# Fused transformer block: gated linear attention, product-key experts, feed-forward, retention, Fourier mixing

A Trainium2 kernel in raw Bass, and a series of changes to it. Each change is traced through the code, then its result is given.

Weight chunks stream through four `RAW` slots on the sync queue. For each chunk outside the `ada` group, which `split_index` leaves out, the scalar engine makes a rounded part `WH` and the vector engine the remainder `WL`, and the tensor engine forms each product with such a chunk from three matmuls into PSUM. The scalar and vector engines empty the banks and do the norms, gates, top-k searches and decays, while GpSimd fills constants, builds one-hot rows and loads tables. Every order between engines is a hand-written semaphore: `landed`, `hi_ready`, `lo_ready` and `chunk_done` run the weight pipeline, `ring_evac` frees banks 0 to 3 where the phases use them as a ring, and named semaphores such as `p_ready` or `qk_ready` tie the engines inside each phase. In loops, `at(first, step, it)` raises the threshold by a fixed step each round.

## The inputs

The reference program's inputs, by name, type and shape:

~~~text
x: float32 [1, 256, 1024]
norm1_g: float32 [1, 1024]
w_in: float32 [1, 1024, 5136]
w_gate_up: float32 [1, 16, 512]
b_gate: float32 [1, 512]
gla_norm_g: float32 [1, 512]
sgu_ln_g: float32 [1, 512]
sgu_ln_b: float32 [1, 512]
sgu_w: float32 [1, 4, 128, 128]
sgu_b: float32 [1, 4, 128]
w_branch_a: float32 [1, 512, 1024]
w_branch_b: float32 [1, 512, 1024]
w_out: float32 [1, 1024, 1024]
norm2_g: float32 [1, 1024]
peer_wq: float32 [1, 1024, 2048]
peer_k1: float32 [1, 128, 128]
peer_k2: float32 [1, 128, 128]
peer_u: float32 [1, 16384, 1024]
peer_v: float32 [1, 16384, 1024]
final_g: float32 [1024]
c_2: float32 [1, 1024]
ctx_2: float32 [1, 256, 1024]
c_ctx_2: float32 [1024]
w_ada_2: float32 [1, 1024, 9216]
b_ada_2: float32 [1, 9216]
norm_ffn1_2: float32 [1, 1024]
w13_ffn1_2: float32 [1, 1024, 5632]
w2_ffn1_2: float32 [1, 2816, 1024]
norm_mix_2: float32 [1, 1024]
w_in_2: float32 [1, 1024, 9216]
decay_fwd_2: float32 [1, 4]
decay_bwd_2: float32 [1, 4]
ret_gn_w_2: float32 [1, 2048]
p_ret_2: float32 [1, 2048, 1024]
p_four_2: float32 [1, 1024, 1024]
w_out_2: float32 [1, 1024, 1024]
norm_ffn2_2: float32 [1, 1024]
w13_ffn2_2: float32 [1, 1024, 5632]
w2_ffn2_2: float32 [1, 2816, 1024]
norm_final_2: float32 [1024]
~~~

## The kernel

This version passes the check below. Parts that the changes do not touch are left out, as marked.

~~~python
import concourse.bass as bass
from concourse import mybir
from contextlib import ExitStack
F32 = mybir.dt.float32
F32R = mybir.dt.float32r
U32 = mybir.dt.uint32
ACT = mybir.ActivationFunctionType
ALU = mybir.AluOpType
AXX = mybir.AxisListType.X
P = 128
D = 1024
KB = D // P
T = 256
TT = T // P
EPS = 1e-6
HEADS = 4
CHUNK = 64
NCK = T // CHUNK
TAU = 16.0
PEER_HEADS, TOPK, NKEYS = 8, 16, 128
SLOTS = PEER_HEADS * TOPK
NEG = -3.0e38
FF = 2816 // P
RH, RV = 4, 512
N_MOD = 9
MODB = N_MOD * KB
ORDER = [
# ... lines 28 to 47 left out
NCH = _n
COLS = {}
# ... lines 50 to 54 left out
NCOLS = _n
def at(first, step, it):
    return first if it is None else it * step + first
class Tally:
    def __init__(self, eng, sem, spacer=None):
        self.eng, self.sem, self.spacer, self.n, self.it, self.per = eng, sem, spacer, 0, None, 0
    def link(self, ins):
        self.n += 1
        ins.then_inc(self.sem, 1)
        self.eng.wait_ge(self.sem, at(self.n, self.per, self.it))
    def apart(self):
        self.eng.sem_inc(self.spacer, 1)
    def begin(self, it, per):
        self.it, self.per, self.start = it, per, self.n
    def end(self, rounds):
        assert self.n - self.start == self.per, (self.n - self.start, self.per)
        self.n = self.start + self.per * rounds
        self.it, self.per = None, 0
class Sems(dict):
    def __init__(self, nc, ctx):
        self.nc, self.ctx = nc, ctx
    def __missing__(self, name):
        self[name] = self.ctx.enter_context(self.nc.semaphore(name))
        return self[name]
def build(nc, a, out):
    ctx = ExitStack()
    with ctx:
# ... lines 82 to 92 left out
        RAW = sb("RAW", [P, 4, 1024], 0)
        WH = sb("WH", [P, 4, 1024], dt=F32R)
        WL = sb("WL", [P, 4, 1024], dt=F32R)
        H = sb("H", [P, KB, T])
        XH = sb("XH", [P, KB, T], dt=F32R)
        XL = sb("XL", [P, KB, T], dt=F32R)
        AH = sb("AH", [P, 2, T], dt=F32R)
        AL = sb("AL", [P, 2, T], dt=F32R)
        REG = place[0]
        G = sb("G", [P, NKEYS, T])
        CL = sb("CL", [P, NCOLS])
        MOD = sb("MOD", [P, MODB, 2])
        SCG = sb("SCG", [P, 3, KB, 2])
        GH = sb("GH", [P, 2, KB, 2])
        ONES = sb("ONES", [P, P])
        ZR = sb("ZR", [P, P])
        EPSC = sb("EPSC", [P, 1])
        LGD = sb("LGD", [P, 4, 8])
        CS = sb("CS", [P, KB, 2])
        assert base + place[0] <= nc.sbuf_usable_end
        PROJ = sb("PROJ", [P, 28, T], REG)
        KT = sb("KT", [P, TT, 512])
        VT = sb("VT", [P, TT, 512])
        SV = sb("SV", [P, TT, 512])
        ALR = sb("ALR", [32, T])
        WA2 = sb("WA2", [17, 512])
        LG1 = sb("LG1", [P, TT, 512])
        LOGA = sb("LOGA", [P, TT, 512])
        EXS = sb("EXS", [P, TT, 512])
        ST = sb("ST", [P, NCK, HEADS * P])
        DEC = sb("DEC", [P, HEADS, NCK])
        OG = sb("OG", [P, HEADS, T])
# ... lines 125 to 127 left out
        RMS = sb("RMS", [P, T])
        UM = sb("UM", [P, P])
        BONES = sb("BONES", [P, 2])
        WST = sb("WST", [P, 4, P])
        BS = sb("BS", [1, 512])
        LNG = sb("LNG", [P, 512])
        LNB = sb("LNB", [P, 512])
        ST6 = sb("ST6", [P, TT, 6])
        MV = sb("MV", [P, TT, 2])
        TMPM = sb("TMPM", [P, 2, T])
        MG = sb("MG", [P, KB, T])
        IDENT = sb("IDENT", [P, P])
        K12T = sb("K12T", [P, 2, P])
        QT = sb("QT", [P, 4, T])
        assert place[0] <= REG + 131072
        MH = sb("MH", [P, KB, T], REG + 28672, dt=F32R)
        ML = sb("ML", [P, KB, T], dt=F32R)
        SC = sb("SC", [P, 16, TT, NKEYS], REG)
        STG = sb("STG", [P, 2, TT, NKEYS])
# ... lines 147 to 149 left out
        CAND = sb("CAND", [P, TT, TOPK, TOPK], REG + 28672)
        CAND2 = sb("CAND2", [P, TT, TOPK, TOPK])
        CV = sb("CV", [P, TT, TOPK])
        CI = sb("CI", [P, TT, TOPK], dt=U32)
        VAL = sb("VAL", [P, TT, PEER_HEADS, TOPK])
        CIU = sb("CIU", [P, TT, PEER_HEADS, TOPK], dt=U32)
        IAU = sb("IAU", [P, 2, TT, PEER_HEADS, TOPK], dt=U32)
        IAF = sb("IAF", [P, 2, TT, PEER_HEADS, TOPK])
        IF = sb("IF", [P, 2, TT, PEER_HEADS, TOPK])
        EQ = sb("EQ", [P, PEER_HEADS, TOPK, TOPK])
        SEL = sb("SEL", [P, 3, TT, PEER_HEADS, TOPK])
        GSUM = sb("GSUM", [P, TT, PEER_HEADS])
        IOTA16 = sb("IOTA16", [P, TOPK])
        assert place[0] <= REG + 65536
        SLT = sb("SLT", [P, 3, T], 16384)
        IOTA = sb("IOTA", [P, P])
        OJ = sb("OJ", [P, 4, 4, P])
        OI = sb("OI", [P, 4, 4, P])
        SJ = sb("SJ", [P, 4, 4])
        HX = sb("HX", [P, KB, 2 * T], 57344)
# ... lines 170 to 172 left out
        HIDH = sb("HIDH", [P, FF, 2 * T], R2, dt=F32R)
        HIDL = sb("HIDL", [P, FF, 2 * T], dt=F32R)
        TA = sb("TA", [P, 2, 2 * T])
        HT = sb("HT", [P, 2, 2 * T])
        TMP16 = sb("TMP16", [P, KB, 2 * T], R2)
        RMS5 = sb("RMS5", [P, 2 * T])
        YRH = sb("YRH", [P, 16, T], R2, dt=F32R)
        YRL = sb("YRL", [P, 16, T], dt=F32R)
        GS = sb("GS", [P, 16, T])
        R3 = place[0]
        QR = sb("QR", [P, 2, T])
        KR = sb("KR", [P, 2, 2 * T])
        VR = sb("VR", [P, 4, RV])
        SG = sb("SG", [P, 4, T])
        EF = sb("EF", [P, 4, T])
        EB = sb("EB", [P, 4, T])
        PT = sb("PT", [P, 4, T])
        ON = sb("ON", [P, TT, RV])
        YT = sb("YT", [P, 4, T])
        RT = sb("RT", [P, 4, T])
        MASK = sb("MASK", [P, 2, 2, T])
        ROPE = sb("ROPE", [P, 2, T])
        assert place[0] <= REG + 131072
        FT = sb("FT", [P, TT, D], R3)
        AB = sb("AB", [P, KB, 2 * T])
        DFTL = sb("DFTL", [P, TT, 2 * T])
        DFTD = sb("DFTD", [P, 2, 2, T])
        YFH = sb("YFH", [P, KB, T], dt=F32R)
        YFL = sb("YFL", [P, KB, T], dt=F32R)
# ... lines 202 to 204 left out
        DIST = sb("DIST", [P, 2, 4, T], 49152)
        IDENT2 = sb("IDENT2", [P, P], 73728)
        OST6 = sb("OST6", [P, TT, 6])
        OMV = sb("OMV", [P, TT, 2])
        assert place[0] <= REG
        ps = ctx.enter_context(nc.psum_tensor("ps", [P, 8, 512], F32))
        def col(name, k):
            return CL[:, COLS[name] + k:COLS[name] + k + 1]
# ... lines 213 to 221 left out
        ADA, ADA_END = C0["ada"], C0["ada"] + MODB
        def split_index(c):
            return c if c < ADA else c - MODB
        U_ALR, U_FEAT = 0, 1
        U_BRANCH = U_FEAT + 28
        U_WOUT = U_BRANCH + 8
        U_WQ = U_WOUT + 8
        U_GATES = U_WQ + 16
        U_PROJ = U_GATES + 16
        U_WOUT2 = U_PROJ + 8
        U_END = U_WOUT2 + 8
        block = ctx.enter_context(nc.Block())
        @block.sync
        def _(sp):
            def load(slot, c, count=0):
                sp.dma_start(RAW[:, slot, :], a["wstream"][c]).then_inc(landed[slot], 16)
            sp.dma_start(H[:, :, :], a["xT"]).then_inc(s["x_landed"], 16)
            for c in range(4):
                load(c, c)
            for dst, name in ((CL[:, :], "cols"), (WA2[:, :], "wa2b"), (UM[:, :], "umat"),
                              (BONES[:, :], "bones"), (WST[:, :, :], "wsT"), (BS[:, :], "bs"),
                              (LNG[:, :], "lng"), (LNB[:, :], "lnb"), (IDENT[:, :], "ident"),
                              (K12T[:, :, :], "k12T"), (CS[:, :, :], "cT"), (LGD[:, 0, :], "decays")):
                sp.dma_start(dst, a[name]).then_inc(s["const_landed"], 16)
            with sp.Fori(0, 18) as it:
                for j in range(4):
                    sp.wait_ge(lo_ready, at(j + 1, 4, it))
                    load(j, it * 4 + (j + 4))
            sp.wait_ge(lo_ready, 73)
            load(0, 76)
            with sp.Fori(0, MODB // 4) as it:
                for j in range(4):
                    sp.wait_ge(chunk_done, at(74 + j, 4, it))
                    load((77 + j) % 4, it * 4 + (77 + j))
            with sp.Fori(0, (NCH - 149) // 4) as it:
                for j in range(4):
                    sp.wait_ge(lo_ready, at(149 + j - 3 - MODB, 4, it))
                    load((149 + j) % 4, it * 4 + (149 + j))
            sp.wait_ge(s["norm_out"], 7)
            sp.dma_start(out, HX[:, :, 0:T]).then_inc(s["out_written"], 16)
            sp.wait_ge(s["out_written"], 16)
        @block.gpsimd
        def _(pool):
            for n, (dst, value) in enumerate(((ONES, 1.0), (ZR, 0.0), (EPSC, EPS), (ALR, 1.0))):
                pool.memset(dst[:, :], value).then_inc(s["pool_consts"], 1)
                pool.wait_ge(s["pool_consts"], n + 1)
            pool.wait_ge(s["const_landed"], 16 * 12)
            pool.memset(WST[64:128, :, 0:64], 0.0).then_inc(s["pool_consts"], 1)
            pool.wait_ge(ring_evac, U_WOUT)
            pool.iota(IOTA16[:, :], [[1, TOPK]], 0, 0, allow_small_or_imprecise_dtypes=True).then_inc(s["iota_ready"], 1)
            pool.wait_ge(s["iota_ready"], 1)
            pool.wait_ge(chunk_done, ADA)
            pool.iota(IOTA[:, :], [[1, P]], 0, 0, allow_small_or_imprecise_dtypes=True).then_inc(s["iota_ready"], 1)
            pool.wait_ge(s["iota_ready"], 2)
            pool.wait_ge(s["slots_ready"], 1)
            with pool.Fori(0, T // 16) as it:
                for q in range(4):
                    pool.wait_ge(s["onehot_used"], at(q + 1, 4, it))
                    pool.tensor_copy(SJ[:, q, :], SLT[:, 1, bass.ds(it * 16 + 4 * q, 4)]).then_inc(s["sj_ready"], 1)
                    pool.wait_ge(s["sj_ready"], at(q + 1, 4, it))
                    pool.sem_inc(s["pool_spacer"], 1)
                    for t in range(4):
                        ins = pool.tensor_scalar(OJ[:, q, t, :], IOTA[:, :], SJ[:, q, t:t + 1], None, ALU.is_equal)
                    ins.then_inc(s["oj_ready"], 1)
            pool.wait_ge(chunk_done, C0["up1"])
            pool.dma_start(HX[:, :, T:2 * T], a["ctxT"]).then_inc(s["ctx_landed"], 16)
            pool.dma_start(IDENT2[:, :], a["ident"]).then_inc(s["tables_landed"], 16)
            pool.wait_ge(s["norm_out"], 3)
            pool.dma_start(DIST[:, :, :, :], a["dist"]).then_inc(s["tables_landed"], 16)
            pool.wait_ge(chunk_done, C0["heads"])
            pool.dma_start(MASK[:, :, :, :], a["mask"]).then_inc(s["tables_landed"], 16)
            pool.dma_start(ROPE[:, :, :], a["rope"]).then_inc(s["tables_landed"], 16)
            pool.wait_ge(s["yr_ready"], RH)
            pool.dma_start(DFTL[:, :, :], a["dftl"]).then_inc(s["tables_landed"], 16)
            pool.dma_start(DFTD[:, :, :, :], a["dftd"]).then_inc(s["tables_landed"], 16)
        @block.scalar
        def _(act):
            step = Tally(act, s["act_step"])
            def split_hi(c, it=None, n=0):
                slot = c % 4
                act.wait_ge(landed[slot], at(16 * (c // 4 + 1), 4 * n, it))
                if c >= 4:
                    act.wait_ge(chunk_done, at(c - 3, n, it))
                act.activation(WH[:, slot, :], RAW[:, slot, :], ACT.Copy).then_inc(hi_ready, 1)
            def norm(n, src, tmp, rms, xh, shift=None, last=False):
                act.activation(tmp, src, ACT.Square).then_inc(s["norm_sq"], 1)
                act.wait_ge(s["norm_sum"], n + 1)
                act.activation(rms, ps[:, 4, 0:rms.shape[1]], ACT.Sqrt, bias=EPSC[:, 0:1],
                               scale=1.0 / D).then_inc(s["norm_rms"], 1)
                if last:
                    return
                act.wait_ge(s["norm_out"], n + 1)
                if shift is None:
                    act.activation(xh, tmp, ACT.Copy).then_inc(s["norm_hi"], 1)
                    return
                for half in range(rms.shape[1] // T):
                    for k in range(KB):
                        cols = slice(half * T, half * T + T)
                        ins = act.activation(xh[:, k, cols], tmp[:, k, cols], ACT.Identity,
                                             bias=shift(k, half))
                ins.then_inc(s["norm_hi"], 1)
            act.wait_ge(s["x_landed"], 16)
            act.wait_ge(s["pool_consts"], 5)
            norm(0, H[:, :, :], TMP8[:, :, :], RMS[:, :], XH[:, :, :])
            split_hi(0)
# ... lines 327 to 334 left out
            with act.Fori(0, 7) as it:
                for j in range(4):
                    split_hi(C0["feat"] + j + 2, it, 4)
                    act.wait_ge(chunk_done, at(C0["feat"] + j + 1, 4, it))
                    act.activation(PROJ[:, bass.ds(it * 4 + j, 1), :], ps[:, (U_FEAT + j) % 4, 0:T].unsqueeze(1),
                                   ACT.Copy).then_inc(ring_evac, 1)
            act.wait_ge(s["z_ready"], 1)
            step.link(act.activation(LG1[:, :, :], ps[:, 4:6, :], ACT.Abs))
            step.link(act.activation(LG1[:, :, :], LG1[:, :, :], ACT.Exp, scale=-1.0))
            act.activation(LG1[:, :, :], LG1[:, :, :], ACT.Ln, bias=ONES[:, 0:1]).then_inc(s["ln_ready"], 1)
            act.wait_ge(s["suffix_ready"], 1)
            act.activation(EXS[:, :, :], ps[:, 6:8, :], ACT.Exp).then_inc(s["exs_ready"], 1)
            act.activation(DEC[:, :, :], ps[:, 4, 0:16].rearrange("p (h c) -> p h c", h=HEADS),
                           ACT.Exp).then_inc(s["exs_ready"], 1)
            act.wait_ge(ring_evac, U_BRANCH)
            act.activation(PROJ[:, 4:8, :], PROJ[:, 4:8, :], ACT.Silu).then_inc(s["r_ready"], 1)
            act.activation(PROJ[:, 8:12, :], PROJ[:, 8:12, :], ACT.Gelu_apprx_tanh).then_inc(s["su_ready"], 1)
            act.activation(PROJ[:, 12:28, :], PROJ[:, 12:28, :], ACT.Sigmoid).then_inc(s["sig_ready"], 1)
            act.wait_ge(s["sgu_var"], 1)
            act.activation(MV[:, :, 1:2], MV[:, :, 1:2], ACT.Sqrt, bias=EPSC[:, 0:1]).then_inc(s["sgu_std"], 1)
            act.wait_ge(s["o_ready"], 1)
            o_ps = ps[:, 4:6, :].rearrange("p b (h t) -> p (b h) t", t=T)
# ... lines 357 to 375 left out
            def query(c, j, it):
                act.wait_ge(chunk_done, at(c + 1, 4, it))
                act.wait_ge(s["scores_ready"], it * 4)
                act.activation(QT[:, j, :], ps[:, (U_WQ + j) % 4, 0:T], ACT.Copy).then_inc(ring_evac, 1)
            def scores(i, j, it):
                act.wait_ge(s["scores_ready"], at(j + 1, 4, it) if it is not None else i + 1)
                dst = SC[:, bass.ds(it * 4 + j, 1), :, :] if it is not None else SC[:, i:i + 1, :, :]
                act.activation(dst, ps[:, 4 + j, 0:2 * P].rearrange("p (o a k) -> p o a k", o=1, a=TT),
                               ACT.Copy).then_inc(s["sc_ready"], 1)
# ... lines 385 to 408 left out
            act.activation(SLT[:, 0:2, :], ps[:, 4, :].rearrange("p (a t) -> p a t", t=T), ACT.Copy)
            act.activation(SLT[:, 2, :], ps[:, 5, 0:T], ACT.Copy).then_inc(s["slots_ready"], 1)
            act.sem_inc(s["g_ready"], 4)
            with act.Fori(0, T // 16) as it:
# ... lines 413 to 416 left out
            PC = C0["peer"]
# ... lines 418 to 449 left out
            def ffn(n, up, down, width):
                with act.Fori(0, FF // 2) as it:
                    for f in range(2):
                        c = up + 2 * f
                        split_hi(c + 2, it, 4)
                        split_hi(c + 3, it, 4)
                        act.wait_ge(chunk_done, at(c + 1, 4, it))
                        act.activation(TA[:, f, 0:width], ps[:, 2 * f, 0:width],
                                       ACT.Silu).then_inc(s["ffn_silu"], 1)
                        act.wait_ge(s["ffn_prod"], at(n * FF + f + 2, 2, it))
                        act.activation(HIDH[:, bass.ds(it * 2 + f, 1), 0:width], HT[:, f, 0:width].unsqueeze(1),
                                       ACT.Copy).then_inc(s["ffn_hi"], 1)
                with act.Fori(0, 5) as it:
                    for j in range(4):
                        split_hi(down + j + 2, it, 4)
                for c in range(down + 22, min(down + 24, NCH)):
                    split_hi(c)
# ... lines 467 to 474 left out
            HC = C0["heads"]
            act.wait_ge(s["tables_landed"], 64)
            with act.Fori(0, RH) as it:
                act.wait_ge(s["p_ready"], it * 1)
                act.activation(EF[:, :, :], DIST[:, 0, :, :], ACT.Exp, scale=LGD[:, 3, bass.ds(it, 1)]).then_inc(s["decay_exp"], 1)
                act.activation(EB[:, :, :], DIST[:, 1, :, :], ACT.Exp, scale=LGD[:, 3, bass.ds(it + RH, 1)]).then_inc(s["decay_exp"], 1)
                for j in range(4):
                    split_hi(HC + j + 2, it, 12)
                act.wait_ge(chunk_done, at(HC + 4, 12, it))
                act.wait_ge(s["pv_ready"], it * 1)
                act.wait_ge(s["qk_ready"], at(1, 1, it))
                act.activation(KR[:, :, T:2 * T], ps[:, 2:4, T:2 * T], ACT.Copy).then_inc(s["kctx_ready"], 1)
                for j in range(4, 8):
                    split_hi(HC + j + 2, it, 12)
# ... lines 489 to 492 left out
                act.wait_ge(chunk_done, at(HC + 12, 12, it))
                act.wait_ge(s["yt_ready"], it * 1)
                act.activation(SG[:, :, :], ps[:, 2:4, :].rearrange("p b (g t) -> p (b g) t", t=T),
                               ACT.Silu).then_inc(s["sg_ready"], 1)
                act.wait_ge(s["o_var"], at(1, 1, it))
                act.activation(OMV[:, :, 1:2], OMV[:, :, 1:2], ACT.Sqrt, bias=EPSC[:, 0:1]).then_inc(s["o_std"], 1)
                act.wait_ge(s["yt_ready"], at(1, 1, it))
                act.activation(YRH[:, bass.ds(it * 4, 4), :], YT[:, :, :], ACT.Copy).then_inc(s["yr_hi"], 1)
            for c in range(8):
                split_hi(C0["four"] + c + 2)
                if c in (3, 7):
                    n = c // 4
                    act.wait_ge(chunk_done, C0["four"] + c + 1)
                    if n == 0:
                        act.wait_ge(s["yr_ready"], RH)
                    act.activation(FT[:, :, n * 512:n * 512 + 512], ps[:, 4 + 2 * n:6 + 2 * n, :],
                                   ACT.Copy).then_inc(s["ft_ready"], 1)
            with act.Fori(0, 4) as it:
                for j in range(4):
                    split_hi(C0["gates"] + j + 2, it, 4)
                    act.wait_ge(chunk_done, at(C0["gates"] + j + 1, 4, it))
                    act.activation(GS[:, bass.ds(it * 4 + j, 1), :], ps[:, (U_GATES + j) % 4, 0:T].unsqueeze(1),
                                   ACT.Sigmoid).then_inc(ring_evac, 1)
            for n in range(KB):
                act.wait_ge(s["dft_tok"], n + 1)
# ... lines 518 to 526 left out
            with act.Fori(0, 2) as it:
                for j in range(4):
                    split_hi(C0["wout2"] + j + 2, it, 4)
            act.wait_ge(ring_evac, U_END)
            norm(5, HX[:, :, 0:T], TMP16[:, :, 0:T], RMS5[:, 0:T], XH2_8,
                 lambda k, half: MOD[:, 48 + k, half:half + 1])
            ffn(1, C0["up2"], C0["down2"], T)
            act.wait_ge(s["hx_ready"], 2)
            norm(6, HX[:, :, 0:T], TMP16[:, :, 0:T], RMS5[:, 0:T], None, last=True)
        @block.vector
        def _(dve):
            step = Tally(dve, s["dve_step"], s["dve_spacer"])
            def split_lo(c, it=None, n=0):
                slot = c % 4
                dve.wait_ge(hi_ready, at(split_index(c) + 1, n, it))
                dve.tensor_tensor(WL[:, slot, :], RAW[:, slot, :], WH[:, slot, :].bitcast(F32),
                                  ALU.subtract).then_inc(lo_ready, 1)
            def norm(n, src, tmp, rms, xh, xl, gain, shift=None, dst=None):
                dve.wait_ge(s["norm_rms"], n + 1)
                step.link(dve.reciprocal(rms, rms))
                o = tmp if dst is None else dst
                for half in range(rms.shape[1] // T):
                    for k in range(KB):
                        cols = slice(half * T, half * T + T)
                        ins = dve.scalar_tensor_tensor(o[:, k, cols], src[:, k, cols], gain(k, half),
                                                       rms[:, cols], ALU.mult, ALU.mult)
                ins.then_inc(s["norm_out"], 1)
                if dst is not None:
                    return
                dve.wait_ge(s["norm_hi"], n + 1 - (n > 2))
                if shift is None:
                    dve.tensor_tensor(xl, tmp, xh.bitcast(F32), ALU.subtract).then_inc(s["norm_lo"], 1)
                    return
                for half in range(rms.shape[1] // T):
                    for k in range(KB):
                        cols = slice(half * T, half * T + T)
                        ins = dve.scalar_tensor_tensor(xl[:, k, cols], tmp[:, k, cols], shift(k, half),
                                                       xh[:, k, cols].bitcast(F32), ALU.add, ALU.subtract)
                ins.then_inc(s["norm_lo"], 1)
# ... lines 566 to 570 left out
            for c in range(0, 13):
                split_lo(c + 2)
                if c == 0:
                    dve.wait_ge(s["pool_consts"], 5)
                    dve.wait_ge(chunk_done, 1)
                    dve.tensor_copy(ALR[0:16, :], ps[0:16, 0, 0:T]).then_inc(ring_evac, 1)
            with dve.Fori(0, 7) as it:
                for j in range(4):
# ... lines 579 to 636 left out
            with dve.Fori(0, 2) as it:
                step.begin(it, 4)
                for j in range(4):
# ... lines 640 to 642 left out
                    dve.tensor_tensor(TMPM[:, :, :].unsqueeze(2),
                                      ps[:, (U_BRANCH + j) % 4, :].rearrange("p (b o t) -> p b o t", b=2, o=1),
                                      gates, ALU.mult).then_inc(ring_evac, 1)
                    dve.wait_ge(ring_evac, at(U_BRANCH + j + 1, 4, it))
                    step.link(dve.tensor_tensor(MG[:, bass.ds(it * 4 + j, 1), :], TMPM[:, 0:1, :], TMPM[:, 1:2, :],
                                                ALU.add))
# ... lines 649 to 652 left out
            with dve.Fori(0, 2) as it:
                for j in range(4):
# ... lines 655 to 657 left out
                    dve.tensor_tensor(H[:, m, :], ps[:, (U_WOUT + j) % 4, 0:T].unsqueeze(1), H[:, m, :],
                                      ALU.add).then_inc(ring_evac, 1)
            norm(1, H[:, :, :], TMP8[:, :, :], RMS[:, :], XH[:, :, :], XL[:, :, :],
                 lambda k, half: col("norm2", k))
# ... lines 662 to 666 left out
            with dve.Fori(0, PEER_HEADS) as it:
                step.begin(it, 11)
                dve.wait_ge(s["sc_ready"], it * 2 + 2)
                step.link(dve.tensor_copy(STG[:, :, :, :], SC[:, bass.ds(it * 2, 2), :, :]))
                units = [(side, tt) for side in range(2) for tt in range(TT)]
                step.apart()
                for sd, tt in units:
                    ins = dve.max(V16[:, sd, tt, 0:8], STG[:, sd, tt, :])
                step.link(ins)
                step.apart()
                for sd, tt in units:
                    dve.max_index(I16[:, sd, tt, 0:8], V16[:, sd, tt, 0:8], STG[:, sd, tt, :])
                    ins = dve.match_replace(STG2[:, sd, tt, :], V16[:, sd, tt, 0:8], STG[:, sd, tt, :], NEG)
                step.link(ins)
                step.apart()
                for sd, tt in units:
                    ins = dve.max(V16[:, sd, tt, 8:16], STG2[:, sd, tt, :])
                step.link(ins)
                step.apart()
                for sd, tt in units:
                    ins = dve.max_index(I16[:, sd, tt, 8:16], V16[:, sd, tt, 8:16], STG2[:, sd, tt, :])
                for tt in range(TT):
# ... lines 689 to 694 left out
                h = bass.ds(it, 1)
                step.link(dve.tensor_copy(IF[:, :, :, h, :].rearrange("p s t o k -> p (s t) o k"),
                                          I16[:, :, :, :].rearrange("p s t (o k) -> p (s t) o k", o=1)))
                step.apart()
                for tt in range(TT):
                    ins = dve.max(CV[:, tt, 0:8], flat[tt])
                step.link(ins)
                step.apart()
                for tt in range(TT):
                    dve.max_index(CI[:, tt, 0:8], CV[:, tt, 0:8], flat[tt])
                    ins = dve.match_replace(flat2[tt], CV[:, tt, 0:8], flat[tt], NEG)
                step.link(ins)
                step.apart()
                for tt in range(TT):
                    ins = dve.max(CV[:, tt, 8:16], flat2[tt])
                step.link(ins)
                step.apart()
                for tt in range(TT):
                    ins = dve.max_index(CI[:, tt, 8:16], CV[:, tt, 8:16], flat2[tt])
                step.link(ins)
# ... lines 715 to 728 left out
            step.link(dve.tensor_copy(IAF[:, :, :, :, :], IAU[:, :, :, :, :]))
            dve.wait_ge(s["iota_ready"], 1)
            for sd in range(2):
                for tt in range(TT):
# ... lines 733 to 757 left out
            step.link(dve.tensor_scalar(GH[:, 1, :, :], MOD[:, 64:72, :], 0.5, None, ALU.mult))
            dve.wait_ge(s["slots_ready"], 1)
            dve.wait_ge(s["iota_ready"], 2)
            with dve.Fori(0, T // 16) as it:
                for q in range(4):
# ... lines 763 to 768 left out
            PC = C0["peer"]
# ... lines 770 to 802 left out
            def ffn(n, up, down, width, halves):
                with dve.Fori(0, FF // 2) as it:
                    for f in range(2):
# ... lines 806 to 810 left out
                        dve.tensor_tensor(HT[:, f, 0:width], TA[:, f, 0:width], ps[:, 2 * f + 1, 0:width],
                                          ALU.mult).then_inc(s["ffn_prod"], 1)
                        dve.wait_ge(s["ffn_hi"], at(n * FF + f + 1, 2, it))
                        dve.tensor_tensor(HIDL[:, bass.ds(it * 2 + f, 1), 0:width], HT[:, f, 0:width].unsqueeze(1),
# ... lines 815 to 826 left out
                        ins = dve.scalar_tensor_tensor(dst, src, GH[:, n, m, half:half + 1], dst, ALU.mult, ALU.add)
                ins.then_inc(s["hx_ready"], 1)
            dve.wait_ge(s["ctx_landed"], 16)
            dve.sem_inc(s["ffn_prod"], 1)
            norm(3, HX, TMP16, RMS5[:, :], XH2_16, XL2_16,
                 lambda k, half: SCG[:, 0, k, half:half + 1], lambda k, half: MOD[:, k, half:half + 1])
            ffn(0, C0["up1"], C0["down1"], 2 * T, 2)
            norm(4, HX, TMP16, RMS5[:, :], XH2_16, XL2_16,
                 lambda k, half: SCG[:, 1, k, half:half + 1], lambda k, half: MOD[:, 24 + k, half:half + 1])
            HC = C0["heads"]
            dve.wait_ge(s["tables_landed"], 64)
            with dve.Fori(0, RH) as it:
                step.begin(it, 7)
                dve.wait_ge(s["decay_exp"], at(2, 2, it))
                dve.tensor_tensor(EF[:, 0:2, :], EF[:, 0:2, :], MASK[:, 0, :, :], ALU.mult)
# ... lines 842 to 847 left out
                for b, dst in ((0, QR), (2, KR)):
# ... lines 849 to 854 left out
                    if b == 0:
                        step.link(ins)
                ins.then_inc(s["qk_ready"], 1)
                for j in range(4, 8):
                    split_lo(HC + j + 2, it, 12)
# ... lines 860 to 862 left out
                dve.scalar_tensor_tensor(PT[:, :, :], ps[:, 0:2, :].rearrange("p b (g t) -> p (b g) t", t=T),
                                         1.0 / 16.0, EF[:, :, :], ALU.mult, ALU.mult).then_inc(s["p_ready"], 1)
                for j in range(10, 12):
                    split_lo(HC + j + 2, it, 12)
                dve.wait_ge(s["pv_ready"], at(1, 1, it))
                for tt in range(TT):
                    ins = dve.bn_stats(OST6[:, tt, :], ps[:, 4 + tt, :])
                step.link(ins)
                step.apart()
                for tt in range(TT):
                    ins = dve.bn_aggr(OMV[:, tt, :], OST6[:, tt, :])
                ins.then_inc(s["o_var"], 1)
                dve.wait_ge(s["o_std"], at(1, 1, it))
                step.link(dve.reciprocal(OMV[:, :, 1:2], OMV[:, :, 1:2]))
                for tt in range(TT):
                    ins = dve.tensor_scalar(ON[:, tt, :], ps[:, 4 + tt, :], OMV[:, tt, 0:1], OMV[:, tt, 1:2],
                                            ALU.subtract, ALU.mult)
                ins.then_inc(s["on_ready"], 1)
                dve.wait_ge(s["on_turned"], at(1, 1, it))
                dve.wait_ge(s["sg_ready"], at(1, 1, it))
                for v in range(4):
                    gain = CL[:, bass.ds(it * 4 + (COLS["gn"] + v), 1)]
                    ins = dve.scalar_tensor_tensor(YT[:, v, :], ps[:, 6 + v // 2, (v % 2) * T:(v % 2) * T + T],
                                                   gain, SG[:, v, :], ALU.mult, ALU.mult)
                ins.then_inc(s["yt_ready"], 1)
                dve.wait_ge(s["yr_hi"], at(1, 1, it))
                dve.tensor_tensor(YRL[:, bass.ds(it * 4, 4), :], YT[:, :, :],
# ... lines 890 to 899 left out
            with dve.Fori(0, 2) as it:
                step.begin(it, 4)
                for j in range(4):
# ... lines 903 to 906 left out
                    dve.tensor_tensor(TMP2[:, :, :].unsqueeze(2),
                                      ps[:, (U_PROJ + j) % 4, :].rearrange("p (b o t) -> p b o t", b=2, o=1),
                                      gates, ALU.mult).then_inc(ring_evac, 1)
                    dve.wait_ge(ring_evac, at(U_PROJ + j + 1, 4, it))
                    step.link(dve.tensor_tensor(MG2[:, bass.ds(it * 4 + j, 1), :], TMP2[:, 0:1, :], TMP2[:, 1:2, :],
                                                ALU.add))
# ... lines 913 to 916 left out
            with dve.Fori(0, 2) as it:
                for j in range(4):
# ... lines 919 to 921 left out
                    dve.scalar_tensor_tensor(HX[:, m, 0:T], ps[:, (U_WOUT2 + j) % 4, 0:T].unsqueeze(1),
                                             MOD[:, bass.ds(it * 4 + (40 + j), 1), 0], HX[:, m, 0:T],
                                             ALU.mult, ALU.add).then_inc(ring_evac, 1)
            norm(5, HX, TMP16, RMS5[:, 0:T], XH2_8, XL2_8,
                 lambda k, half: SCG[:, 2, k, half:half + 1], lambda k, half: MOD[:, 48 + k, half:half + 1])
# ... lines 927 to 929 left out
        def _(pe):
            def split_ready(c, it=None, n=0):
                pe.wait_ge(lo_ready, at(split_index(c) + 1, n, it))
            def bank_free(u, it=None, n=4):
                if u >= 4:
                    pe.wait_ge(ring_evac, at(u - 3, n, it))
            def product(dst, wh, wl, xh, xl, start, stop, check=True):
                pe.matmul(dst, wh, xh, start=start, stop=False, skip_group_check=not check)
                pe.matmul(dst, wh, xl, start=False, stop=False, skip_group_check=not check)
                return pe.matmul(dst, wl, xh, start=False, stop=stop, skip_group_check=not check)
            def feature_chunk(c, dst, xh, xl, it=None, n=0, k0=0, start=True, stop=True, inc=True):
                split_ready(c, it, n)
                slot = c % 4
                for k in range(KB):
                    w = slice(k * P, k * P + P)
                    ins = product(dst, WH[:, slot, w], WL[:, slot, w], xh[:, k0 + k, :], xl[:, k0 + k, :],
                                  start and k == 0, stop and k == KB - 1)
                ins.then_inc(chunk_done, 1)
            def token_chunk(c, part, bank, tiles, xh, xl, it=None, n=0):
                split_ready(c, it, n)
                slot = c % 4
                for kk in range(2):
                    k = 2 * part + kk
                    w = slice(kk * 512, kk * 512 + 512)
                    for tt in range(tiles):
                        t = slice(tt * P, tt * P + P)
                        dst = ps[:, bank + tt, :]
                        pe.matmul(dst, xh[:, k, t], WH[:, slot, w], start=(k == 0), stop=False)
                        pe.matmul(dst, xl[:, k, t], WH[:, slot, w], start=False, stop=False)
                        ins = pe.matmul(dst, xh[:, k, t], WL[:, slot, w], start=False, stop=(k == KB - 1))
                ins.then_inc(chunk_done, 1)
            def norm_sum(n, tmp, width):
                pe.wait_ge(s["norm_sq"], n + 1)
                for k in range(KB):
                    ins = pe.matmul(ps[:, 4, 0:width], ONES[:, :], tmp[:, k, 0:width], start=(k == 0), stop=(k == KB - 1))
                ins.then_inc(s["norm_sum"], 1)
            pe.wait_ge(s["pool_consts"], 5)
            norm_sum(0, TMP8, T)
            pe.wait_ge(s["norm_lo"], 1)
            feature_chunk(0, ps[:, 0, 0:T], XH, XL)
            for c in range(1, 13):
                n, part = divmod(c - 1, 4)
                if n == 2 and part == 0:
                    pe.wait_ge(s["tok_ready"], 1)
                token_chunk(c, part, 4 + 2 * (n % 2), TT, XH, XL)
            pe.wait_ge(ring_evac, 1)
            with pe.Fori(0, 7) as it:
                for j in range(4):
                    pe.wait_ge(ring_evac, it * 4 + max(j - 2, 0))
                    feature_chunk(C0["feat"] + j, ps[:, (U_FEAT + j) % 4, 0:T], XH, XL, it, 4)
            pe.wait_ge(s["const_landed"], 16 * 12)
            pe.wait_ge(s["tok_ready"], 3)
# ... lines 982 to 992 left out
            pe.wait_ge(s["kdec_ready"], 1)
            pe.wait_ge(ring_evac, U_BRANCH)
            for c in range(NCK):
                rows = slice((c % 2) * CHUNK, (c % 2) * CHUNK + CHUNK)
# ... lines 997 to 1038 left out
            pe.wait_ge(s["norm_lo"], 2)
            def scores(j, it):
                pe.wait_ge(ring_evac, at(U_WQ + j + 1, 4, it))
                pe.wait_ge(s["sc_ready"], it * 4)
                for tt in range(TT):
                    ins = pe.matmul(ps[:, 4 + j, tt * P:tt * P + P], QT[:, j, tt * P:tt * P + P], K12T[:, j % 2, :],
                                    start=True, stop=True)
                ins.then_inc(s["scores_ready"], 1)
            with pe.Fori(0, 4) as it:
                for j in range(4):
                    bank_free(U_WQ + j, it)
                    feature_chunk(C0["wq"] + j, ps[:, (U_WQ + j) % 4, 0:T], XH, XL, it, 4)
                    if j:
                        scores(j - 1, it)
                scores(3, it)
            pe.wait_ge(s["cs_ready"], 1)
            pe.wait_ge(s["sc_ready"], 16)
            with pe.Fori(0, MODB // 4) as it:
                for j in range(4):
                    c = ADA + j
# ... lines 1059 to 1078 left out
            PC = C0["peer"]
            def up(e, c, it=None):
                feature_chunk(c, ps[:, e % 4, 0:T], XH, XL, it, 8)
# ... lines 1082 to 1110 left out
            def ffn(n, upc, downc, width, xh, xl):
                with pe.Fori(0, FF // 2) as it:
                    for j in range(4):
                        pe.wait_ge(s["ffn_prod"], at(n * FF + j // 2, 2, it))
                        feature_chunk(upc + j, ps[:, j, 0:width], xh, xl, it, 4)
                pe.wait_ge(s["ffn_lo"], FF * (n + 1))
                def hidden(c, k, it=None, step_=4, first=False, last=False):
                    split_ready(c, it, step_)
                    kk = slice(k, k + 1) if it is None else bass.ds(it * 4 + k, 1)
                    for m in range(KB):
                        w = slice(m * P, m * P + P)
                        if width > T:
                            dst, opens = ps[:, m, :].unsqueeze(1), True
                        else:
                            dst, opens = ps[:, 4 + m // 2, (m % 2) * T:(m % 2) * T + T].unsqueeze(1), m % 2 == 0
                        ins = product(dst, WH[:, c % 4, w], WL[:, c % 4, w], HIDH[:, kk, 0:width], HIDL[:, kk, 0:width],
                                      first and opens, last, check=False)
                    ins.then_inc(chunk_done, 1)
                hidden(downc, 0, first=True)
                with pe.Fori(0, 5) as it:
                    for j in range(4):
                        hidden(downc + 1 + j, 1 + j, it)
                hidden(downc + 21, 21, last=True)
# ... lines 1134 to 1139 left out
            HC = C0["heads"]
            with pe.Fori(0, RH) as it:
                pe.wait_ge(s["p_ready"], it * 1)
                pe.wait_ge(s["sg_ready"], it * 1)
                for j in range(2):
                    feature_chunk(HC + j, ps[:, j, 0:T], XH2_16[:, :, 0:T], XL2_16[:, :, 0:T], it, 12)
                for j in range(2, 4):
                    feature_chunk(HC + j, ps[:, j, :], XH2_16, XL2_16, it, 12)
                pe.wait_ge(s["on_ready"], it * 1)
                pe.wait_ge(s["yt_ready"], it * 1)
                for j in range(4):
                    token_chunk(HC + 4 + j, j, 4, 4, XH2_16, XL2_16, it, 12)
                pe.wait_ge(s["qk_ready"], at(1, 1, it))
                pe.wait_ge(s["kctx_ready"], at(1, 1, it))
                for jt in range(4):
# ... lines 1155 to 1158 left out
                for j in range(4):
                    feature_chunk(HC + 8 + j, ps[:, 2 + j // 2, (j % 2) * T:(j % 2) * T + T],
                                  XH2_16[:, :, 0:T], XL2_16[:, :, 0:T], it, 12)
                pe.wait_ge(s["p_ready"], at(1, 1, it))
                pe.wait_ge(s["v_ready"], at(1, 1, it))
                for tt in range(TT):
                    for jt in range(4):
                        ins = pe.matmul(ps[:, 4 + tt, :], PT[:, jt, tt * P:tt * P + P], VR[:, jt, :],
                                        start=(jt == 0), stop=(jt == 3))
                ins.then_inc(s["pv_ready"], 1)
                pe.wait_ge(s["on_ready"], at(1, 1, it))
                for v in range(4):
                    for tt in range(TT):
                        t0 = (v % 2) * T + tt * P
                        ins = pe.transpose(ps[:, 6 + v // 2, t0:t0 + P], ON[:, tt, v * P:v * P + P], IDENT2[:, :])
                ins.then_inc(s["on_turned"], 1)
            pe.wait_ge(s["on_ready"], RH)
            pe.wait_ge(s["yt_ready"], RH)
            for c in range(8):
                token_chunk(C0["four"] + c, c % 4, 4 + 2 * (c // 4), TT, XH2_16, XL2_16)
            pe.wait_ge(s["sg_ready"], RH)
            with pe.Fori(0, 4) as it:
                for j in range(4):
                    bank_free(U_GATES + j, it)
# ... lines 1183 to 1192 left out
            pe.wait_ge(s["ab_ready"], KB)
            pe.wait_ge(ring_evac, U_PROJ)
            for n in range(KB):
                dst = ps[:, n // 2, (n % 2) * T:(n % 2) * T + T]
# ... lines 1197 to 1202 left out
            pe.wait_ge(s["yf_ready"], 1)
            pe.wait_ge(s["yr_ready"], RH)
            with pe.Fori(0, 2) as it:
                for j in range(4):
# ... lines 1207 to 1222 left out
    def features(w):
        k, n = w.shape
        return w.reshape(k // P, P, n // P, P).transpose(2, 1, 0, 3).reshape(n // P, P, -1)
    def tokens(w):
        return w.reshape(4, 2, P, 512).transpose(0, 2, 1, 3).reshape(4, P, 1024)
    def vec(v):
        return v.reshape(-1, P).T
# ... lines 1230 to 1244 left out
    def ffn(w13, w2):
        f = features(w13).reshape(2, FF, P, 1024).transpose(1, 0, 2, 3).reshape(2 * FF, P, 1024)
        return [f, w2.reshape(FF, P, D)]
# ... lines 1248 to 1261 left out
    def acts(v):
        return v.T.reshape(KB, P, T).transpose(1, 0, 2)
# ... lines 1264 to 1299 left out
def kernel(**inputs):
# ... lines 1301 to 1306 left out
    for n, v in laid.items():
        arrays[f"in_{n}"] = v
        args[n] = nc.dram_tensor(f"in_{n}", v.shape, mybir.dt.from_np(v.dtype), kind="ExternalInput").ap()
    out = nc.dram_tensor("out_0", (P, KB, T), F32, kind="ExternalOutput").ap()
# ... lines 1311 to 1315 left out
~~~

## The check

Each version is built for the chip and then run in the instruction-level simulator with its race detector on. The run must end, and the outputs must be finite and agree with the reference within bounds. A version can fail by a data race (a PSUM bank conflict among them), a semaphore race, a deadlock, NaN or inf, wrong values, a read of memory that it has not written, or a refusal by the build. The simulator fills memory that was never written with NaN and refuses most reads of bytes that still belong to an earlier tile.

## Change 1, to the kernel above

~~~diff
--- before.py
+++ after.py
@@ -879,7 +879,7 @@
                                             ALU.subtract, ALU.mult)
                 ins.then_inc(s["on_ready"], 1)
                 dve.wait_ge(s["on_turned"], at(1, 1, it))
-                dve.wait_ge(s["sg_ready"], at(1, 1, it))
+                dve.wait_ge(s["sg_ready"], at(2, 1, it))
                 for v in range(4):
                     gain = CL[:, bass.ds(it * 4 + (COLS["gn"] + v), 1)]
                     ins = dve.scalar_tensor_tensor(YT[:, v, :], ps[:, 6 + v // 2, (v % 2) * T:(v % 2) * T + T],
@@ -966,16 +966,16 @@
             pe.wait_ge(s["pool_consts"], 5)
             norm_sum(0, TMP8, T)
             pe.wait_ge(s["norm_lo"], 1)
-            feature_chunk(0, ps[:, 0, 0:T], XH, XL)
+            feature_chunk(0, ps[:, 3, 0:T], XH, XL)
             for c in range(1, 13):
                 n, part = divmod(c - 1, 4)
                 if n == 2 and part == 0:
                     pe.wait_ge(s["tok_ready"], 1)
                 token_chunk(c, part, 4 + 2 * (n % 2), TT, XH, XL)
-            pe.wait_ge(ring_evac, 1)
+            pe.wait_ge(ring_evac, U_FEAT)
             with pe.Fori(0, 7) as it:
                 for j in range(4):
-                    pe.wait_ge(ring_evac, it * 4 + max(j - 2, 0))
+                    bank_free(U_FEAT + j, it)
                     feature_chunk(C0["feat"] + j, ps[:, (U_FEAT + j) % 4, 0:T], XH, XL, it, 4)
             pe.wait_ge(s["const_landed"], 16 * 12)
             pe.wait_ge(s["tok_ready"], 3)
@@ -1039,11 +1039,12 @@
             pe.wait_ge(s["norm_lo"], 2)
             def scores(j, it):
                 pe.wait_ge(ring_evac, at(U_WQ + j + 1, 4, it))
-                pe.wait_ge(s["sc_ready"], it * 4)
+                pe.wait_ge(s["sc_ready"], at(j + 1, 4, it))
                 for tt in range(TT):
                     ins = pe.matmul(ps[:, 4 + j, tt * P:tt * P + P], QT[:, j, tt * P:tt * P + P], K12T[:, j % 2, :],
                                     start=True, stop=True)
                 ins.then_inc(s["scores_ready"], 1)
+            pe.sem_inc(s["scores_ready"], 4)
             with pe.Fori(0, 4) as it:
                 for j in range(4):
                     bank_free(U_WQ + j, it)
@@ -1052,7 +1053,7 @@
                         scores(j - 1, it)
                 scores(3, it)
             pe.wait_ge(s["cs_ready"], 1)
-            pe.wait_ge(s["sc_ready"], 16)
+            pe.wait_ge(s["sc_ready"], 16 + 4)
             with pe.Fori(0, MODB // 4) as it:
                 for j in range(4):
                     c = ADA + j
@@ -1159,24 +1160,24 @@
                 for j in range(4):
                     feature_chunk(HC + 8 + j, ps[:, 2 + j // 2, (j % 2) * T:(j % 2) * T + T],
                                   XH2_16[:, :, 0:T], XL2_16[:, :, 0:T], it, 12)
-                pe.wait_ge(s["p_ready"], at(1, 1, it))
+                pe.wait_ge(s["p_ready"], at(2, 1, it))
                 pe.wait_ge(s["v_ready"], at(1, 1, it))
                 for tt in range(TT):
                     for jt in range(4):
                         ins = pe.matmul(ps[:, 4 + tt, :], PT[:, jt, tt * P:tt * P + P], VR[:, jt, :],
                                         start=(jt == 0), stop=(jt == 3))
                 ins.then_inc(s["pv_ready"], 1)
-                pe.wait_ge(s["on_ready"], at(1, 1, it))
+                pe.wait_ge(s["on_ready"], at(2, 1, it))
                 for v in range(4):
                     for tt in range(TT):
                         t0 = (v % 2) * T + tt * P
                         ins = pe.transpose(ps[:, 6 + v // 2, t0:t0 + P], ON[:, tt, v * P:v * P + P], IDENT2[:, :])
                 ins.then_inc(s["on_turned"], 1)
-            pe.wait_ge(s["on_ready"], RH)
-            pe.wait_ge(s["yt_ready"], RH)
+            pe.wait_ge(s["on_ready"], RH + 1)
+            pe.wait_ge(s["yt_ready"], RH + 1)
             for c in range(8):
                 token_chunk(C0["four"] + c, c % 4, 4 + 2 * (c // 4), TT, XH2_16, XL2_16)
-            pe.wait_ge(s["sg_ready"], RH)
+            pe.wait_ge(s["sg_ready"], RH + 1)
             with pe.Fori(0, 4) as it:
                 for j in range(4):
                     bank_free(U_GATES + j, it)
~~~

This change moves the first feature_chunk to PSUM bank 3, guards the feature loop with bank_free, pre-increments scores_ready on the tensor engine, and raises several wait thresholds there and one on the vector engine. Two things are to be checked: whether the vector copy into ALR reads the bank that chunk wrote, and whether every raised threshold on sc_ready, p_ready, on_ready, yt_ready and sg_ready is reached.

`feature_chunk(0, ps[:, 3, 0:T], XH, XL)` puts its sums in bank 3 and raises `chunk_done` to 1. Behind `dve.wait_ge(chunk_done, 1)` the vector engine runs `dve.tensor_copy(ALR[0:16, :], ps[0:16, 0, 0:T])`, which still names bank 0. Apart from bank 3, the tensor engine's early work is `norm_sum` in bank 4 and `token_chunk` in banks 4 to 7. The feature loop reaches bank 0 at `j` = 3, but it stands behind `pe.wait_ge(ring_evac, U_FEAT)`, and that first count comes from this same copy. Bank 0 is therefore unwritten when the copy reads it.

Among the thresholds, `p_ready` gains 1 per round on the vector engine, which then waits for `pv_ready` at `at(1, 1, it)`. The tensor engine raises `pv_ready` only after `pe.wait_ge(s["p_ready"], at(2, 1, it))`. In round 0 it wants 2 and finds 1, while the vector engine wants `pv_ready` 1: a circle. The heads loop comes long after the first chunk, so the read of unwritten bank 0 is met first.

Verdict: it reads memory that it has not written, or goes out of bounds.

Result: the version read memory that it had not written, or went out of bounds.

~~~text
RuntimeError: Attempt to read data for psum tensor ps (id: 1) accessed memory that's uninitialized
~~~

## Change 2, to the kernel above

~~~diff
--- before.py
+++ after.py
@@ -56,14 +56,14 @@
 def at(first, step, it):
     return first if it is None else it * step + first
 class Tally:
-    def __init__(self, eng, sem, spacer=None):
-        self.eng, self.sem, self.spacer, self.n, self.it, self.per = eng, sem, spacer, 0, None, 0
+    def __init__(self, eng, sem):
+        self.eng, self.sem, self.n, self.it, self.per = eng, sem, 0, None, 0
     def link(self, ins):
         self.n += 1
         ins.then_inc(self.sem, 1)
         self.eng.wait_ge(self.sem, at(self.n, self.per, self.it))
     def apart(self):
-        self.eng.sem_inc(self.spacer, 1)
+        self.eng.wait_ge(self.sem, 1)
     def begin(self, it, per):
         self.it, self.per, self.start = it, per, self.n
     def end(self, rounds):
@@ -269,7 +269,6 @@
             pool.memset(WST[64:128, :, 0:64], 0.0).then_inc(s["pool_consts"], 1)
             pool.wait_ge(ring_evac, U_WOUT)
             pool.iota(IOTA16[:, :], [[1, TOPK]], 0, 0, allow_small_or_imprecise_dtypes=True).then_inc(s["iota_ready"], 1)
-            pool.wait_ge(s["iota_ready"], 1)
             pool.wait_ge(chunk_done, ADA)
             pool.iota(IOTA[:, :], [[1, P]], 0, 0, allow_small_or_imprecise_dtypes=True).then_inc(s["iota_ready"], 1)
             pool.wait_ge(s["iota_ready"], 2)
@@ -279,7 +278,6 @@
                     pool.wait_ge(s["onehot_used"], at(q + 1, 4, it))
                     pool.tensor_copy(SJ[:, q, :], SLT[:, 1, bass.ds(it * 16 + 4 * q, 4)]).then_inc(s["sj_ready"], 1)
                     pool.wait_ge(s["sj_ready"], at(q + 1, 4, it))
-                    pool.sem_inc(s["pool_spacer"], 1)
                     for t in range(4):
                         ins = pool.tensor_scalar(OJ[:, q, t, :], IOTA[:, :], SJ[:, q, t:t + 1], None, ALU.is_equal)
                     ins.then_inc(s["oj_ready"], 1)
@@ -535,7 +533,7 @@
             norm(6, HX[:, :, 0:T], TMP16[:, :, 0:T], RMS5[:, 0:T], None, last=True)
         @block.vector
         def _(dve):
-            step = Tally(dve, s["dve_step"], s["dve_spacer"])
+            step = Tally(dve, s["dve_step"])
             def split_lo(c, it=None, n=0):
                 slot = c % 4
                 dve.wait_ge(hi_ready, at(split_index(c) + 1, n, it))
~~~

This change drops both spacer semaphores, makes apart a wait for dve_step to reach 1, and removes the GpSimd wait on iota_ready between the two iota instructions. Two things are to be checked: whether each vector step after apart, and each tensor_scalar reading SJ, starts after its input is written, and whether iota_ready at 1 still means IOTA16 is complete.

Each printed `step.apart()` stands behind a `step.link(...)`. `link` attaches an increment of `dve_step` to its instruction and waits for `at(self.n, self.per, self.it)`, in the top-k loop 11·it + n with n at least 1. When `apart` is reached, that count is there, so its wait for 1 passes. The order of the data lies in `link`: the `STG` copy is complete before `dve.max` reads it, and the last `max` before `max_index`. The earlier members of a group precede the last one in the strict FIFO, and `link` waits for that last one.

For `SJ`, `pool.wait_ge(s["sj_ready"], at(q + 1, 4, it))` remains between the copy and the four `tensor_scalar` reads.

The two iotas each add 1 to `iota_ready`. By the GPSIMD page of the Trainium skill, an instruction completes when all eight cores have finished, and a core starts the next one only after its share of the one before. The second iota cannot complete ahead of the first, so a value of 1 means `IOTA16` is written.

Verdict: it passes the check.

Result: the version passed the check.

## Change 3, on top of change 2

~~~diff
--- before.py
+++ after.py
@@ -62,8 +62,6 @@
         self.n += 1
         ins.then_inc(self.sem, 1)
         self.eng.wait_ge(self.sem, at(self.n, self.per, self.it))
-    def apart(self):
-        self.eng.wait_ge(self.sem, 1)
     def begin(self, it, per):
         self.it, self.per, self.start = it, per, self.n
     def end(self, rounds):
@@ -262,13 +260,15 @@
             sp.wait_ge(s["out_written"], 16)
         @block.gpsimd
         def _(pool):
-            for n, (dst, value) in enumerate(((ONES, 1.0), (ZR, 0.0), (EPSC, EPS), (ALR, 1.0))):
-                pool.memset(dst[:, :], value).then_inc(s["pool_consts"], 1)
-                pool.wait_ge(s["pool_consts"], n + 1)
+            pool.memset(ONES[:, :], 1.0).then_inc(s["pool_consts"], 1)
+            pool.memset(ZR[:, :], 0.0).then_inc(s["pool_consts"], 1)
+            pool.memset(EPSC[:, :], EPS).then_inc(s["pool_consts"], 1)
+            pool.memset(ALR[:, :], 1.0).then_inc(s["pool_consts"], 1)
             pool.wait_ge(s["const_landed"], 16 * 12)
             pool.memset(WST[64:128, :, 0:64], 0.0).then_inc(s["pool_consts"], 1)
             pool.wait_ge(ring_evac, U_WOUT)
             pool.iota(IOTA16[:, :], [[1, TOPK]], 0, 0, allow_small_or_imprecise_dtypes=True).then_inc(s["iota_ready"], 1)
+            pool.wait_ge(s["iota_ready"], 1)
             pool.wait_ge(chunk_done, ADA)
             pool.iota(IOTA[:, :], [[1, P]], 0, 0, allow_small_or_imprecise_dtypes=True).then_inc(s["iota_ready"], 1)
             pool.wait_ge(s["iota_ready"], 2)
@@ -278,6 +278,7 @@
                     pool.wait_ge(s["onehot_used"], at(q + 1, 4, it))
                     pool.tensor_copy(SJ[:, q, :], SLT[:, 1, bass.ds(it * 16 + 4 * q, 4)]).then_inc(s["sj_ready"], 1)
                     pool.wait_ge(s["sj_ready"], at(q + 1, 4, it))
+                    pool.wait_ge(s["slots_ready"], 1)
                     for t in range(4):
                         ins = pool.tensor_scalar(OJ[:, q, t, :], IOTA[:, :], SJ[:, q, t:t + 1], None, ALU.is_equal)
                     ins.then_inc(s["oj_ready"], 1)
@@ -480,7 +481,6 @@
                     split_hi(HC + j + 2, it, 12)
                 act.wait_ge(chunk_done, at(HC + 4, 12, it))
                 act.wait_ge(s["pv_ready"], it * 1)
-                act.wait_ge(s["qk_ready"], at(1, 1, it))
                 act.activation(KR[:, :, T:2 * T], ps[:, 2:4, T:2 * T], ACT.Copy).then_inc(s["kctx_ready"], 1)
                 for j in range(4, 8):
                     split_hi(HC + j + 2, it, 12)
@@ -667,20 +667,16 @@
                 dve.wait_ge(s["sc_ready"], it * 2 + 2)
                 step.link(dve.tensor_copy(STG[:, :, :, :], SC[:, bass.ds(it * 2, 2), :, :]))
                 units = [(side, tt) for side in range(2) for tt in range(TT)]
-                step.apart()
                 for sd, tt in units:
                     ins = dve.max(V16[:, sd, tt, 0:8], STG[:, sd, tt, :])
                 step.link(ins)
-                step.apart()
                 for sd, tt in units:
                     dve.max_index(I16[:, sd, tt, 0:8], V16[:, sd, tt, 0:8], STG[:, sd, tt, :])
                     ins = dve.match_replace(STG2[:, sd, tt, :], V16[:, sd, tt, 0:8], STG[:, sd, tt, :], NEG)
                 step.link(ins)
-                step.apart()
                 for sd, tt in units:
                     ins = dve.max(V16[:, sd, tt, 8:16], STG2[:, sd, tt, :])
                 step.link(ins)
-                step.apart()
                 for sd, tt in units:
                     ins = dve.max_index(I16[:, sd, tt, 8:16], V16[:, sd, tt, 8:16], STG2[:, sd, tt, :])
                 for tt in range(TT):
@@ -693,20 +689,16 @@
                 h = bass.ds(it, 1)
                 step.link(dve.tensor_copy(IF[:, :, :, h, :].rearrange("p s t o k -> p (s t) o k"),
                                           I16[:, :, :, :].rearrange("p s t (o k) -> p (s t) o k", o=1)))
-                step.apart()
                 for tt in range(TT):
                     ins = dve.max(CV[:, tt, 0:8], flat[tt])
                 step.link(ins)
-                step.apart()
                 for tt in range(TT):
                     dve.max_index(CI[:, tt, 0:8], CV[:, tt, 0:8], flat[tt])
                     ins = dve.match_replace(flat2[tt], CV[:, tt, 0:8], flat[tt], NEG)
                 step.link(ins)
-                step.apart()
                 for tt in range(TT):
                     ins = dve.max(CV[:, tt, 8:16], flat2[tt])
                 step.link(ins)
-                step.apart()
                 for tt in range(TT):
                     ins = dve.max_index(CI[:, tt, 8:16], CV[:, tt, 8:16], flat2[tt])
                 step.link(ins)
@@ -866,7 +858,6 @@
                 for tt in range(TT):
                     ins = dve.bn_stats(OST6[:, tt, :], ps[:, 4 + tt, :])
                 step.link(ins)
-                step.apart()
                 for tt in range(TT):
                     ins = dve.bn_aggr(OMV[:, tt, :], OST6[:, tt, :])
                 ins.then_inc(s["o_var"], 1)
~~~

This change removes apart and its calls, unrolls the GpSimd memsets without waits between them, restores the iota_ready wait, adds a slots_ready wait, and drops the scalar engine's qk_ready wait before its KR copy. Two things are to be checked: whether pool_consts at 5 means every constant is written, and whether that copy stays apart from the vector engine's accesses to PSUM banks 2 and 3.

Five memsets each add 1 to `pool_consts`, so a value of 5 does count all of them. What is lost is the order among them. `EPSC` is `[P, 1]`, so its memset covers 128 partitions and core 4 writes 64 to 79. The memset of `WST[64:128, :, 0:64]` starts at partition 64. The cores take 16 partitions each from an instruction's start, so there core 0 writes 64 to 79.

The only wait between them is `pool.wait_ge(s["const_landed"], 16 * 12)`, which counts twelve sync-queue loads and no memset. The Trainium skill's GPSIMD page says that consecutive Pool instructions are no barrier between the cores. Core 0 can therefore write those 16 partitions while core 4 still writes `EPSC` there. Two cores writing one group of 16 at once is unsafe on the chip, whatever the bytes.

The `KR` copy is a second fault: without `qk_ready` nothing holds it behind the vector engine's reads of banks 2 and 3. It lies in the heads loop, long after these opening memsets, so the memsets fail first.

Verdict: it fails with a data race.

Result: the version failed with a data race.

~~~text
RaceCondition: Serialization hazard (Pool instruction with Q7 core 4 writing SBUF partitions 64-79 then Pool instruction with Q7 core 0 writing SBUF partitions 64-79): the earlier instruction is Pool instruction #7 and engine Pool is only synchronized with Pool instructions through #4 when the current instruction issues; two Q7 cores both reading, or both writing, the same 16 SBUF partitions at the same time can corrupt data and hang the Pool engine (seen on trn2 hardware). Make the Pool engine wait for the earlier instruction's completion before it issues the current one.
Earlier instruction:
I-329 :  PL Memset out=[dt.float32@EPSC_64_set:[[1, 128], [1, 1]]] mode=Const constant=897988541  update:S[pool_consts]++1
Current instruction:
[cut]
~~~
